# A change to a kernel

A Trainium2 kernel in Tile. Each change is traced through the code before it is run; then its result is given, and at the end why.

## The inputs

From the reference program:

~~~python
D_MODEL = 2048
BATCH = 1
SEQ = 256
DEPTH = 1
CHUNK = 64
D_MIX = D_MODEL
D_MLSTM = D_MIX // 2
MLSTM_HEADS = 4
MLSTM_HEAD_DIM = D_MLSTM // MLSTM_HEADS
D_RGLRU = D_MIX - D_MLSTM
RG_BLOCKS = 8
RG_BLOCK_DIM = D_RGLRU // RG_BLOCKS
CONV_WIDTH = 4
RG_C = 8.0
D_FF = 5632
FFN_WEIGHT = 0.5
ALPHA = float((2 * DEPTH) ** 0.25)
BETA = float((8 * DEPTH) ** -0.25)
LN_EPS = 1e-5
N_SUBLAYERS = 3
IN_COLS = 4 * D_MLSTM + 2 * MLSTM_HEADS + 2 * D_RGLRU
kernel_name = "hybrid_mlstm_rglru_macaron_block"
_drawn_inputs = setup_inputs
def setup_inputs(seed: int = 0) -> dict:
    key = jax.random.key(seed)
    ks = jax.random.split(key, 24)
    nrm = jax.random.normal
    f32 = jnp.float32
    x = nrm(ks[0], (BATCH, SEQ, D_MODEL), f32)
    c = nrm(ks[1], (BATCH, D_MODEL), f32)
    w_ada = nrm(ks[2], (DEPTH, D_MODEL, N_SUBLAYERS * 3 * D_MODEL), f32) * D_MODEL ** -0.5
    b_ada = 0.01 * nrm(ks[3], (DEPTH, N_SUBLAYERS * 3 * D_MODEL), f32)
    ffn1_w13 = nrm(ks[4], (DEPTH, D_MODEL, 2 * D_FF), f32) * D_MODEL ** -0.5
    ffn1_w2 = nrm(ks[5], (DEPTH, D_FF, D_MODEL), f32) * (D_FF ** -0.5 * BETA)
    w_in = nrm(ks[6], (DEPTH, D_MODEL, IN_COLS), f32) * D_MODEL ** -0.5
    f_start = 4 * D_MLSTM + MLSTM_HEADS
    b_in = 0.01 * nrm(ks[7], (DEPTH, IN_COLS), f32)
    b_in = b_in.at[:, f_start:f_start + MLSTM_HEADS].add(
        jnp.linspace(3.0, 6.0, MLSTM_HEADS, dtype=f32))
    mlstm_norm_g = 1.0 + 0.02 * nrm(ks[8], (DEPTH, MLSTM_HEADS, MLSTM_HEAD_DIM), f32)
    rg_conv_w = nrm(ks[9], (DEPTH, CONV_WIDTH, D_RGLRU), f32) * CONV_WIDTH ** -0.5
    rg_conv_b = 0.01 * nrm(ks[10], (DEPTH, D_RGLRU), f32)
    rg_wa = nrm(ks[11], (DEPTH, RG_BLOCKS, RG_BLOCK_DIM, RG_BLOCK_DIM), f32) * RG_BLOCK_DIM ** -0.5
    rg_ba = 0.01 * nrm(ks[12], (DEPTH, D_RGLRU), f32)
    rg_wx = nrm(ks[13], (DEPTH, RG_BLOCKS, RG_BLOCK_DIM, RG_BLOCK_DIM), f32) * RG_BLOCK_DIM ** -0.5
    rg_bx = 0.01 * nrm(ks[14], (DEPTH, D_RGLRU), f32)
    a_pow = jax.random.uniform(ks[15], (DEPTH, D_RGLRU), f32, 0.9, 0.999)
    p = a_pow ** (1.0 / RG_C)
    rg_lambda = jnp.log(p) - jnp.log1p(-p)
    w_out = nrm(ks[16], (DEPTH, D_MIX, D_MODEL), f32) * (D_MIX ** -0.5 * BETA)
    ffn2_w13 = nrm(ks[17], (DEPTH, D_MODEL, 2 * D_FF), f32) * D_MODEL ** -0.5
    ffn2_w2 = nrm(ks[18], (DEPTH, D_FF, D_MODEL), f32) * (D_FF ** -0.5 * BETA)
    ln_g = 1.0 + 0.02 * nrm(ks[19], (DEPTH, N_SUBLAYERS, D_MODEL), f32)
    ln_b = 0.01 * nrm(ks[20], (DEPTH, N_SUBLAYERS, D_MODEL), f32)
    return {"x": x, "c": c, "w_ada": w_ada, "b_ada": b_ada,
            "ffn1_w13": ffn1_w13, "ffn1_w2": ffn1_w2,
            "w_in": w_in, "b_in": b_in, "mlstm_norm_g": mlstm_norm_g,
            "rg_conv_w": rg_conv_w, "rg_conv_b": rg_conv_b,
            "rg_wa": rg_wa, "rg_ba": rg_ba, "rg_wx": rg_wx, "rg_bx": rg_bx,
            "rg_lambda": rg_lambda, "w_out": w_out,
            "ffn2_w13": ffn2_w13, "ffn2_w2": ffn2_w2,
            "ln_g": ln_g, "ln_b": ln_b}
def setup_inputs(seed=0):
    import zlib
    import numpy as np
    out = dict(_drawn_inputs(seed))
    spreads = {}
    factors = {'b_ada': 4.294,
     'mlstm_norm_g': 8.0,
     'rg_conv_b': 8.0,
     'rg_ba': 8.0,
     'rg_bx': 8.0,
     'ln_b': 2.912}
    for name, (base, spread) in spreads.items():
        noise = np.random.default_rng([zlib.crc32(name.encode()), seed]).standard_normal(out[name].shape)
        drawn = base * np.exp(spread * noise) if base else spread * noise
        out[name] = __import__('jax').numpy.asarray(drawn.astype(out[name].dtype))
    for name, factor in factors.items():
        out[name] = (out[name] * factor).astype(out[name].dtype)
    return out
~~~

## The kernel

This version passes the check below. Parts that the changes do not touch are left out, as marked.

~~~python
from contextlib import ExitStack, contextmanager
from functools import partial
from itertools import chain
import numpy as np
import concourse.bass as bass
import concourse.tile as tile
from concourse import mybir
from concourse._compat import with_exitstack
from concourse.masks import make_identity
F32 = mybir.dt.float32
F32R = mybir.dt.float32r
AF = mybir.ActivationFunctionType
ALU = mybir.AluOpType
P = 128
D = 2048
S = 256
KT = D // P
NT = S // P
DFF = 5632
NFF = DFF // P
H = 4
DH = 256
CW = 4
RG_C = 8.0
ALPHA = float(2.0 ** 0.25)
EPS = 1e-5
GRP = 8
STAGES = (2, 3, 4, 7)
RAMP = 32
EARLY = (0, 1, 2)
RAMP_RATE = (0.75, 0.67, 0.88, 0.6)
FFN1_RATE = 0.74
MIX_RATE = dict(o=1.2, x=0.8, g=0.4, v=0.4, k=1.25, q=0.5, heads=0.0, out=1.0)
FFN2_RATE = 0.58
MIXED = (2, 3, 4)
MOD_ACT = (3, 2)
SLOT = 2176
AFF = 1536
NORM_DVE = 1024
@with_exitstack
def block_kernel(ctx: ExitStack, tc: tile.TileContext, a: dict, out: bass.AP):
    nc = tc.nc
    cst = ctx.enter_context(tc.tile_pool(name="cst", bufs=1))
    big = ctx.enter_context(tc.tile_pool(name="big", bufs=1))
    wp = ctx.enter_context(tc.tile_pool(name="wp", bufs=1))
    psp = ctx.enter_context(tc.tile_pool(name="psp", bufs=8, space=bass.MemoryType.PSUM))
    sm = ctx.enter_context(tc.tile_pool(name="sm", bufs=4))
    ph = ctx.enter_context(tc.tile_pool(name="ph", bufs=1))
    dram = ctx.enter_context(tc.tile_pool(name="dram", bufs=1, space=bass.MemoryType.DRAM))
    def slot(name, dtype=F32):
        return ph.tile([P, SLOT], dtype, tag="slot", bufs=6, name=name)
    def spare():
        return [slot(w, F32R)[:, 0:2048] for w in ("sh", "sl")]
    def bank(name):
        return psp.tile([P, 512], F32, tag="ps", name=name)
    def raw_tile(name):
        return wp.tile([P, 2048], F32, tag="raw", bufs=4, name=name)
    credit = [0.0, 0.0]
    fine = [False]
    def load(src, name, into=None):
        tick()
        raw = raw_tile("r" + name)
        nc.sync.dma_start(raw, src)
        return raw, name, into
    def split(tile, act, low):
        raw, name, into = tile
        hi, lo = into() if into else [wp.tile([P, 2048], F32R, tag=w, bufs=3, name=w[0] + name) for w in ("hi", "lo")]
        step = 512 if fine[0] else 2048
        cols = [slice(c, c + step) for c in range(0, 2048, step)]
        for w in cols:
            act.copy(cut(hi, w), like(raw[:, w], hi))
        for w in cols:
            low.tensor_sub(cut(lo, w), like(raw[:, w], lo), cut(hi, w).bitcast(F32))
        return hi, lo
    def load_w(src, name, into=None):
        return split(load(src, name, into), nc.scalar, nc.vector)
    def cut(t, w):
        return t[:, w] if len(t.shape) == 2 else t[:, w.start // P:w.stop // P, :]
    def like(ap, t):
        return ap if len(t.shape) == 2 else ap.rearrange("p (a b) -> p a b", b=P)
    class Pinned:
        def __init__(self, engine):
            self.engine = engine
            self.last = None
        def __getattr__(self, op):
            def issue(*args, **kw):
                self.last = getattr(self.engine, op)(*args, **kw)
                tc.keep_in_program_order(self.last)
                return self.last
            return issue
    V, A, G, T = (Pinned(e) for e in (nc.vector, nc.scalar, nc.gpsimd, nc.tensor))
    marks = []
    @contextmanager
    def marked():
        with ExitStack() as stack:
            for m in marks:
                stack.enter_context(tc.issue_after(m))
            marks.clear()
            yield
    @contextmanager
    def behind():
        with ExitStack() as stack:
            for e in (V, A, G):
                stack.enter_context(tc.issue_after(e.last.ins))
            yield
    ident = cst.tile([P, P], F32, name="ident")
    make_identity(nc, ident)
    mhalf = cst.tile([P, 1], F32, name="mhalf")
    nc.gpsimd.memset(mhalf, -0.5)
    def rows_of(ps, col):
        for k in range(4):
            nc.tensor.transpose(ps[:, k * P:(k + 1) * P], col[:, k:k + 1].to_broadcast([P, P]), ident)
    scb = big.tile([P, D], F32, tag="scb", name="scb")
    sc = cst.tile([P, KT], F32, name="sc")
    nc.scalar.dma_start(sc, a["c"])
    nc.scalar.activation(sc, sc, AF.Silu)
    for n in range(4):
        ps = bank(f"pc{n}")
        rows_of(ps, sc[:, 4 * n:4 * n + 4])
        nc.scalar.copy(scb[:, n * 512:(n + 1) * 512], ps)
    x = big.tile([P, NT, D], F32, tag="x", name="x")
    u2 = big.tile([P, KT, 2, S], F32R, name="u2")
    uh, ul = u2[:, :, 0, :], u2[:, :, 1, :]
    badac = cst.tile([P, 3, 3, KT], F32, name="badac")
    adac = cst.tile([P, 3, 3, KT], F32, name="adac")
    modc = adac[:, :, 0:2, :]
    gate = big.tile([P, D], F32, tag="gate", name="gate")
    todo = list(enumerate(_ada_tiles()))
    def ada_tile(vec=nc.vector, raw=None):
        i, (s, j, kt) = todo.pop(0)
        if raw is None:
            raw = raw_tile(f"ada{i}")
        nc.sync.dma_start(raw, a["w_ada"][i])
        vec.tensor_tensor_reduce(raw, raw, scb, 1.0, badac[:, s, j, kt:kt + 1], ALU.mult, ALU.add,
                                       adac[:, s, j, kt:kt + 1])
    def ada_until(s, j, kt):
        while any(key == (s, j, kt) for _, key in todo):
            ada_tile()
    def tick():
        credit[0] += credit[1]
        while todo and credit[0] >= 1.0:
            credit[0] -= 1.0
            ada_tile()
    def gate_rows(s, weight):
        pt = bank(f"adag{s}")
        nc.tensor.transpose(pt[0:KT, 0:P], adac[:, s, 2, :], ident)
        row = sm.tile([KT, P], F32, tag="grow", bufs=1, name=f"grow{s}")
        nc.scalar.mul(row, pt[0:KT, 0:P], weight)
        line = dram.tile([1, D], F32, name=f"line{s}")
        nc.gpsimd.dma_start(line.rearrange("o (k p) -> (o k) p", p=P), row)
        nc.gpsimd.dma_start(gate, line.to_broadcast([P, D]))
    def rstd_of(var, name):
        v = sm.tile([P, 1], F32, tag="ve", name="ve" + name)
        nc.gpsimd.tensor_scalar_add(v, var, EPS)
        r = sm.tile([P, 1], F32, tag="rs", name="rs" + name)
        nc.gpsimd.tensor_tensor(r, v, mhalf, op=ALU.pow)
        return r
    def stats_of(src, name, vec=nc.vector):
        st = sm.tile([P, 4, 6], F32, tag="st", name="st" + name)
        for n in range(4):
            vec.bn_stats(st[:, n, :], src[:, n * 512:(n + 1) * 512])
        return st
    def aggr(st, name, vec=nc.vector):
        mv = sm.tile([P, 2], F32, tag="mv", name="mv" + name)
        vec.bn_aggr(mv, st.rearrange("p a b -> p (a b)"))
        return mv, rstd_of(mv[:, 1:2], name)
    def moments(st, nm, vec=nc.vector):
        mv, r = aggr(st, nm, vec)
        b = sm.tile([P, 1], F32, tag="nb", name="nb" + nm)
        nc.scalar.mul(b, mv[:, 0:1], -1.0)
        nc.scalar.activation(b, b, AF.Copy, scale=r)
        return mv, r, b
    def normed(st, t, n, nm, on_vector=0):
        mv, r, b = moments(st, nm)
        for k in range(0, D, 512):
            c = slice(k, k + 512)
            if k < on_vector:
                nc.vector.tensor_scalar(n[:, c], x[:, t, c], mv[:, 0:1], r, op0=ALU.subtract, op1=ALU.mult)
            else:
                nc.scalar.activation(n[:, c], x[:, t, c], AF.Identity, bias=b, scale=r)
    def modulate(s, ns, k0, k, act=nc.scalar, vec=nc.vector):
        for kt in range(k0, k0 + k, 2):
            w = min(2, k0 + k - kt)
            ps = bank(f"tu{s}_{kt}")
            for j in range(w):
# ... lines 186 to 188 left out
            u = sm.tile([P, 2, S], F32, tag="u", bufs=2, name=f"u{s}_{kt}")
            for j in range(w):
                act.activation(u[:, j, :], ps[:, j * S:(j + 1) * S], AF.Identity,
                                     bias=modc[:, s, 0, kt + j:kt + j + 1],
                                     scale=modc[:, s, 1, kt + j:kt + j + 1])
            act.copy(uh[:, kt:kt + w, :], u[:, 0:w, :])
            vec.tensor_sub(ul[:, kt:kt + w, :], u[:, 0:w, :], uh[:, kt:kt + w, :].bitcast(F32))
    def ln_rows(s):
        gb = []
        for w in ("ln_g", "ln_b"):
            r = raw_tile(f"{w}{s}")
            nc.sync.dma_start(r, a[w][s:s + 1, :].to_broadcast([P, D]))
            gb.append(r)
        return gb
    def stat_w(ps, hl, w0=0, k0=0, k=KT, first=True, last=True):
        hi, lo = hl
        for j in range(k):
            w = slice(w0 + j * P, w0 + (j + 1) * P)
            st = first and j == 0
            sp = last and j == k - 1
            nc.tensor.matmul(ps, hi[:, w], uh[:, k0 + j, :], start=st, stop=False)
            nc.tensor.matmul(ps, hi[:, w], ul[:, k0 + j, :], start=False, stop=False)
            nc.tensor.matmul(ps, lo[:, w], uh[:, k0 + j, :], start=False, stop=sp)
    def stat_u(ps, hl):
        hi, lo = hl
        ws = [slice(k * P, (k + 1) * P) for k in range(KT)]
        for k, w in enumerate(ws):
            nc.tensor.matmul(ps, hi[:, w], u2[:, k].rearrange("p w b -> p (w b)"), start=k == 0, stop=False)
        for k, w in enumerate(ws):
            nc.tensor.matmul(ps[:, 0:S], lo[:, w], uh[:, k, :], start=False, stop=k == KT - 1)
    def mov_t(ps, hl, acth, actl, k0, t, first, last, te=nc.tensor, part=slice(0, 512)):
        hi, lo = hl
        tk = slice(t * P, (t + 1) * P)
        for j in range(4):
            w = slice(j * 512 + part.start, j * 512 + part.stop)
            o = like(ps[:, part], hi)
            te.matmul(o, acth[:, k0 + j, tk], cut(hi, w), start=first and j == 0, stop=False)
            te.matmul(o, acth[:, k0 + j, tk], cut(lo, w), start=False, stop=False)
            mm = te.matmul(o, actl[:, k0 + j, tk], cut(hi, w), start=False, stop=last and j == 3)
        return mm
    pend = []
    def later(tiles, work):
        pend.append([tiles, work])
    def tile_done(mm):
        for p in pend:
            p[0] -= 1
        while pend and pend[0][0] <= 0:
            with tc.issue_after(mm.ins):
                pend.pop(0)[1]()
    def flush():
        while pend:
            pend.pop(0)[1]()
    def mov_w(pss, hl, acth, actl, k0, first, last):
        for t in range(NT):
            mm = mov_t(pss[t], hl, acth, actl, k0, t, first, last)
        tile_done(mm)
        return mm
    def half(t):
        return lambda: [u[:, :, t * P:(t + 1) * P] for u in (uh, ul)]
    def rows(k):
        return lambda: [u2[:, i:i + 4].rearrange("p a w b -> p (a w b)") for i in (k, k + 4)]
    def residual(s, t, n, y, sts):
        c = slice(n * 512, (n + 1) * 512)
        g = sm.tile([P, 512], F32, tag="gy", bufs=2, name=f"gy{s}{t}{n}")
        nc.vector.tensor_mul(g, y, gate[:, c])
        (nc.gpsimd if sts else nc.vector).tensor_add(x[:, t, c], x[:, t, c], g)
        if sts:
            nc.vector.bn_stats(sts[t][:, n, :], x[:, t, c])
    def scale_x():
        for t in range(NT):
            A.mul(x[:, t, :], x[:, t, :], ALPHA)
    def rstd_in_order(var, nm, sign=1.0):
        v = sm.tile([P, 1], F32, tag="ve", name="ve" + nm)
        G.tensor_scalar(v, var, sign, EPS, op0=ALU.mult, op1=ALU.add)
        r = sm.tile([P, 1], F32, tag="rs", name="rs" + nm)
        G.tensor_tensor(r, v, mhalf, op=ALU.pow)
        return r
    def boundary(s, ps, hls, order, mm, sts, following):
        cs = [slice(c, c + 512) for c in range(0, D, 512)]
        g, b = ln_rows(s)
        if following:
            tiles, nm = following
            fw = {k: load(tiles[k], f"{nm}{k}")[0] for k in (0, 1)}
            sbt = sm.tile([P, 2], F32, tag="sb", bufs=1, name=f"sb{s}")
            sb, sbs = sbt[:, 0:1], sbt[:, 1:2]
        def products(t):
            for n in order[t]:
                if (t, n) not in ps:
                    ps[t, n] = bank(f"tl{s}{t}{n}")
                for args in mm(ps[t, n], t, n):
                    yield args
        def take(t, n, part=slice(0, 512), i=None):
            gy = sm.tile([P, 512], F32, tag="gy", bufs=2, name=f"gy{s}{t}{n}")[:, part]
            c = slice(n * 512 + part.start, n * 512 + part.stop)
            V.tensor_mul(gy, ps[t, n][:, part], gate[:, c])
            yield
            V.tensor_add(x[:, t, c], x[:, t, c], gy)
            yield
            V.bn_stats(sts[t][:, n if i is None else i, :], x[:, t, c])
            yield
        def norm(t):
            mv = sm.tile([P, 2], F32, tag="mv", name=f"mvp{s}{t}")
            V.bn_aggr(mv, sts[t][:, 0:4 + (t and not following), :].rearrange("p a b -> p (a b)"))
            r = rstd_in_order(mv[:, 1:2], f"p{s}{t}")
            sq = sm.tile([P, 2, 4], F32, tag="sq", bufs=2, name=f"sq{s}{t}")
# ... lines 294 to 296 left out
            for n, c in enumerate(cs):
                if following:
                    V.scalar_tensor_tensor(x[:, t, c], x[:, t, c], r, b[:, c], op0=ALU.mult, op1=ALU.add,
                                           accum_out=sq[:, 0, n:n + 1])
                    junk = sm.tile([P, 512], F32, tag="u", bufs=2, name=f"junk{s}{t}{n}")
# ... lines 302 to 307 left out
            if following:
                tot = sm.tile([P, 4], F32, tag="tot", bufs=2, name=f"tot{s}{t}")
# ... lines 310 to 314 left out
                nm_ = sm.tile([P, 2], F32, tag="nb", name=f"nbn{s}{t}")
# ... lines 316 to 319 left out
        def n_of(t, n, k):
            m, r, nb = mrb[t]
            if k < 2:
                V.tensor_scalar(n[:, cs[k]], x[:, t, cs[k]], m, r, op0=ALU.add, op1=ALU.mult)
            else:
                A.activation(n[:, cs[k]], x[:, t, cs[k]], AF.Identity, bias=nb, scale=r)
        def turned(t, n, k):
            pt = bank(f"tu{s}{t}_{k}")
            for j in range(4):
                T.transpose(pt[:, j * P:(j + 1) * P], n[:, (4 * k + j) * P:(4 * k + j + 1) * P], ident)
            return pt
        def u_of(t, pt, k, u=None):
            whole = u is not None
            if not whole:
                u = sm.tile([P, 4, P], F32, tag="u", bufs=2, name=f"u{s}{t}_{k}")
            for j in range(4):
                h, m = (modc[:, s + 1, i, 4 * k + j:4 * k + j + 1] for i in range(2))
                if t and k == 0 and j > 1:
                    V.tensor_scalar(u[:, j, :], pt[:, j * P:(j + 1) * P], m, h, op0=ALU.mult, op1=ALU.add)
                else:
                    A.activation(u[:, j, :], pt[:, j * P:(j + 1) * P], AF.Identity, bias=h, scale=m)
            if not whole:
                split_u(t, u, k)
        def split_u(t, u, k):
            tk = slice(t * P, (t + 1) * P)
            A.copy(uh[:, 4 * k:4 * k + 4, tk], u)
            V.tensor_sub(ul[:, 4 * k:4 * k + 4, tk], u, uh[:, 4 * k:4 * k + 4, tk].bitcast(F32))
        def whole_t(ps, raw, u, k, js=range(4)):
            for j in js:
                T.matmul(ps, u[:, j, :], raw[:, cs[j]], start=k == 0 and j == 0, stop=k == 3 and j == 3)
        def high(k):
            hl[k] = [wp.tile([P, 2048], F32R, tag=w, bufs=3, name=f"{w[0]}{nm}{k}") for w in ("hi", "lo")]
            A.copy(hl[k][0], fw[k])
        def low(k, part=cs):
            for c in part:
                V.tensor_sub(hl[k][1][:, c], fw[k][:, c], hl[k][0][:, c].bitcast(F32))
        def takes(t, ns):
            for n in ns:
                yield from take(t, n)
        def run(steps, m=100):
            for _ in range(m):
                if next(steps, steps) is steps:
                    return
        mrb, pss, hl = {}, [], {}
# ... lines 364 to 452 left out
    def new_stats(s):
        return [sm.tile([P, 5, 6], F32, tag="sts", bufs=2, name=f"sts{s}{t}") for t in range(NT)]
    def ffn(s, w13, w2, start, following=None):
        nonlocal x, gate
        yacc = [slot(f"yacc{t}")[:, 0:D] for t in range(NT)]
        groups = [list(range(g, min(g + GRP, NFF))) for g in range(0, NFF, GRP)]
        hts = {}
        evac = []
        b0 = RAMP // 4 if start else 0
        sts = new_stats(s)
        def new_h(gi):
            hts[gi] = [slot(f"{w}{gi}", F32R)[:, 0:GRP * S].rearrange("p (a b) -> p a b", a=GRP) for w in ("hth", "htl")]
        def rows_block(b, pg=None, first=None):
            i = 8 * (b - b0)
            if pg is None:
                pg = [bank(f"fg{s}{b}{t}") for t in range(NT)]
                for k in range(4):
                    mov_w(pg, load_w(w13[i + k], f"fg{s}_{b}{k}"), uh, ul, k * 4, k == 0, k == 3)
            pv = [bank(f"fv{s}{b}{t}") for t in range(NT)]
            for k in range(4):
                if first and k == 0:
                    tile = first
                else:
                    tile = load(w13[i + 4 + k], f"fv{s}_{b}{k}")
                    with marked():
                        tile = split(tile, nc.scalar, nc.vector)
                mov_w(pv, tile, uh, ul, k * 4, k == 0, k == 3)
            if 4 * b // GRP not in hts:
                new_h(4 * b // GRP)
            gated(b, pg, pv)
        def gated(b, g, v, fresh=None):
            sg = []
            for t in range(NT):
                w = sm.tile([P, 512], F32, tag="u", bufs=2, name=f"sg{s}{b}{t}")
                nc.scalar.activation(w, g[t], AF.Silu)
                nc.vector.tensor_mul(w, w, v[t])
                sg.append(w)
            later(2, lambda: turn(b, sg, fresh))
        def turn(b, sg, fresh=None):
            if fresh is not None:
                new_h(fresh)
            hth, htl = hts[4 * b // GRP]
            i = 4 * b % GRP
            for t in range(NT):
# ... lines 497 to 500 left out
                ps = ps.rearrange("p (a b) -> p a b", a=4)
                nc.scalar.copy(hth[:, i:i + 4, tk], ps)
                nc.vector.tensor_sub(htl[:, i:i + 4, tk], ps, hth[:, i:i + 4, tk].bitcast(F32))
        units = RAMP // 2
        blocks = RAMP // 4
        room, sgs = {}, {}
        def rooms():
            extra = [slot(f"extra{i}")[:, 0:D] for i in range(2)]
            homes = [None, extra[0], extra[1], yacc[0], gate, yacc[1], x[:, 0, :], x[:, 1, :]]
            for b in range(1, blocks):
                q4 = [homes[b][:, 512 * i:512 * (i + 1)] for i in range(4)]
                room[2 * b], room[2 * b + 1] = q4[0:2], q4[2:4]
            return homes[2:4]
        def ramp(ns):
# ... lines 515 to 518 left out
            for st, k in enumerate(STAGES):
                credit[:] = 0.0, RAMP_RATE[st]
                first, last = st == 0, st == len(STAGES) - 1
                if last:
                    new_h(0)
                held = {}
                hls, ahead = ahead, {}
                def tile_of(i):
                    nonlocal n_w
                    if i not in hls:
                        hls[i] = load_w(a["w13_r"][n_w], f"ra{n_w}")
                        n_w += 1
                    return hls[i]
                def banks(q):
                    if q < 2:
                        if first:
                            kept[q] = [bank(f"kp{q}{t}") for t in range(NT)]
                        return kept[q]
                    return [bank(f"rp{st}_{q}{t}") for t in range(NT)]
                def products(q, pss, j0, nj):
                    a0, a1 = j0 == 0, j0 + nj == k
                    if q in kept:
                        a0, a1 = a0 and first, a1 and last
                    for j in range(j0, j0 + nj):
                        tile_of((q * k + j) // 4)
                    for t in range(NT):
                        tk = slice(t * P, (t + 1) * P)
                        for j in range(j0, j0 + nj):
                            hi, lo = tile_of((q * k + j) // 4)
                            w = slice((q * k + j) % 4 * 512, (q * k + j) % 4 * 512 + 512)
                            nc.tensor.matmul(pss[t], uh[:, k0 + j, tk], hi[:, w], start=a0 and j == j0, stop=False)
                            nc.tensor.matmul(pss[t], uh[:, k0 + j, tk], lo[:, w], start=False, stop=False)
                            mm = nc.tensor.matmul(pss[t], ul[:, k0 + j, tk], hi[:, w], start=False,
                                                  stop=a1 and j == j0 + nj - 1)
                    return mm
                if first:
# ... lines 555 to 567 left out
                for q in range(units):
                    if q == units - 2 and not last:
                        k1 = k0 + k
                        for i in range((q * k) // 4, units * k // 4):
# ... lines 572 to 576 left out
                    if q in held:
                        pss = held[q]
                        mm = products(q, pss, 1, k - 1)
                    else:
                        pss = banks(q)
                        mm = products(q, pss, 0, k)
                    tile_done(mm)
                    if q not in kept:
                        for ps, p in zip(pss, room[q]):
                            if first:
                                nc.scalar.copy(p, ps)
                            else:
                                nc.vector.tensor_add(p, p, ps)
                    if last and q % 2:
                        b = q // 2
                        g, v = (kept.get(i) or room[i] for i in (q - 1, q))
                        if b == 2:
                            gated(b, g, v, fresh=1)
                        elif b < 4:
                            gated(b, g, v)
                        else:
                            sgs[b] = room[9] if b == 5 else g
                            for t in range(NT):
                                nc.scalar.activation(sgs[b][t], g[t], AF.Silu)
                                nc.vector.tensor_mul(sgs[b][t], sgs[b][t], v[t])
                k0 += k
        def g1(gi):
            grp = groups[gi]
            if start and gi in (2, 3):
                new_h(gi)
                b = 2 * gi
                later(1, lambda: turn(b, sgs[b]))
                later(3, lambda: turn(b + 1, sgs[b + 1]))
                if gi == 3:
                    later(3, fetch)
                return
            for b in range(grp[0] // 4, grp[-1] // 4 + 1):
                if b or start:
                    rows_block(b)
        def fetch():
            with tc.issue_after(evac[-1].ins):
                nc.scalar.dma_start(bq, a["b_s"])
                nc.scalar.dma_start(rgp, a["rgp"])
            for t in range(NT):
                nc.scalar.dma_start(x[:, t, :], a["x"][t * P:(t + 1) * P, :])
            scale_x()
        def g2(gi):
            grp = groups[gi]
            hth, htl = hts[gi]
            nk = len(grp) // 4
            for n in range(4):
                c = slice(n * 512, (n + 1) * 512)
# ... lines 629 to 632 left out
                          k == 0, k == nk - 1)
                for t in range(NT):
                    if gi == 0:
                        evac.append(nc.scalar.copy(yacc[t][:, c], pss[t]))
                    else:
                        nc.vector.tensor_add(yacc[t][:, c], yacc[t][:, c], pss[t])
        def w2_tile(gi, n, k, pss):
            hth, htl = hts[gi]
            kg = 2 * gi + k
            if k == 0:
                pss[n] = [bank(f"py{gi}_{n}_{t}") for t in range(NT)]
            mov_w(pss[n], load_w(w2[kg * 4 + n], f"w2{s}_{kg}_{n}"), hth, htl, k * 4, k == 0, k == 1)
            if k:
                c = slice(n * 512, (n + 1) * 512)
                for t in range(NT):
                    nc.vector.tensor_add(yacc[t][:, c], yacc[t][:, c], pss[n][t])
        parts = []
        def token_sums():
            home = big.tile([P, 2, KT, P], F32R, tag="x", name="sums")
            ah = raw_tile("usum").rearrange("p (k b) -> p k b", k=8)
            nc.vector.tensor_add(ah, uh[:, 0:8, :].bitcast(F32), ul[:, 0:8, :].bitcast(F32))
            a11, a12, a21, a22 = (ah[:, k:k + 4, t * P:(t + 1) * P] for t in range(NT) for k in (0, 4))
            ss = raw_tile("ssum").rearrange("p (k b) -> p k b", k=KT)
            s1, s2, s3, s4 = (ss[:, 4 * i:4 * i + 4, :] for i in range(4))
            nc.vector.tensor_add(s1, a21, a22)
            nc.vector.tensor_sub(s2, s1, a11)
            nc.vector.tensor_sub(s3, a11, a21)
            nc.vector.tensor_sub(s4, a12, s2)
            sh, sl = home[:, 0], home[:, 1]
            nc.scalar.copy(sh, ss)
            nc.vector.tensor_sub(sl, ss, sh.bitcast(F32))
            parts[:] = sh, sl
        held = {}
        def fetch_w(b, j):
            tag = {0: "scb", 1: "gate"}.get(j)
            nm = f"b{b}_{j}"
            t = big.tile([P, 2048], F32, tag=tag, name=nm) if tag else raw_tile(nm)
            nc.sync.dma_start(t, w13[8 * b + (0, 4, 1, 5)[j]])
            held[b, j] = t
        def mixed(b, ws, more):
            sh, sl = parts
            r = [held.pop((b, j)) for j in range(4)]
            def parted(j, nm):
                return split((r[j], f"{nm}{s}_{b}", None), nc.scalar, nc.vector)
            def product(ps, hl, acth, actl, k0, t, first, last):
                tile_done(mov_t(ps, hl, acth, actl, k0, t, first, last))
            def plain(pss, k, at, first, last):
                tile_k = load_w(w13[8 * b + at + k], f"f{s}_{b}{at}{k}")
                for t in range(NT):
                    mm = mov_t(pss[t], tile_k, uh, ul, 4 * k, t, first[t], last[t])
                tile_done(mm)
            def part_bank(nm):
                return bank(f"{nm}{s}_{b}")
            def half_tile(tag, nm):
                return sm.tile([P, 512], F32, tag=tag, bufs=2, name=f"{nm}{s}{b}")
            sub = nc.vector.tensor_sub
            add = nc.vector.tensor_add
            p1 = part_bank("m1")
            product(p1, parted(0, "q1"), uh, ul, 0, 0, True, True)
            next(ws)()
            g = [part_bank("fg0"), part_bank("fg1")]
            v = [part_bank("fv0"), None]
            product(g[0], parted(2, "q2"), uh, ul, 4, 0, True, False)
            plain(g, 2, 0, (False, True), (False, False))
            product(v[0], parted(3, "q3"), sh, sl, 12, 0, True, False)
            sub(r[0], r[1], r[0])
            sub(r[1], r[3], r[1])
            sub(r[3], r[3], r[0])
            w0 = half_tile("u", "wa")
            nc.scalar.copy(w0, p1)
            next(ws)()
            p6 = part_bank("m6")
            product(p6, parted(3, "q6"), sh, sl, 4, 0, True, True)
            z0 = half_tile("gy", "za")
            add(z0, w0, p6)
            plain(g, 3, 0, (False, False), (True, False))
            sub(r[2], r[2], r[3])
            if more:
                fetch_w(b + 1, 3)
            p7 = part_bank("m7")
            product(p7, parted(1, "q7"), sh, sl, 8, 0, True, True)
            z1 = half_tile("gy", "zb")
            add(z1, z0, p7)
            next(ws)()
            if more:
                fetch_w(b + 1, 1)
            p5 = part_bank("m5")
            product(p5, parted(0, "q5"), sh, sl, 0, 0, True, True)
            add(z0, z0, p5)
            add(w0, w0, g[0])
            nc.scalar.activation(w0, w0, AF.Silu)
            next(ws)()
            if more:
                fetch_w(b + 1, 0)
            product(g[1], parted(2, "q4"), uh, ul, 4, 1, False, True)
            w1 = half_tile("u", "wb")
            add(w1, z1, g[1])
            nc.scalar.activation(w1, w1, AF.Silu)
            add(z1, z1, p5)
            v[1] = part_bank("fv1")
            plain(v, 2, 4, (False, True), (False, False))
            if more:
                fetch_w(b + 1, 2)
            plain(v, 3, 4, (False, False), (True, True))
            for t, (w, z) in enumerate(((w0, z0), (w1, z1))):
                add(z, z, v[t])
                nc.vector.tensor_mul(w, w, z)
            if 4 * b // GRP not in hts:
                new_h(4 * b // GRP)
            later(3, lambda: turn(b, [w0, w1]))
        ps_last = {}
        behind_t = []
        def g2_kept(gi):
            hth, htl = hts[gi]
            for n in range(4):
                for t in range(NT):
                    ps_last[t, n] = bank(f"tl{s}{t}{n}")
            for k, n in ((0, 0), (1, 0), (0, 1), (1, 1), (0, 2), (0, 3), (1, 2), (1, 3)):
                hl = load_w(w2[(2 * gi + k) * 4 + n], f"w2{s}_{2 * gi + k}_{n}")
                if k and n > 1:
                    mov_t(ps_last[0, n], hl, hth, htl, k * 4, 0, False, False)
                    behind_t.append((n, hl))
                else:
                    mov_w([ps_last[t, n] for t in range(NT)], hl, hth, htl, k * 4, k == 0, False)
        done = 0
        if start is not None:
            ramp(start)
            credit[:] = 0.0, FFN1_RATE
            done = 2
            g2(0)
            flush()
        else:
            pg, first = nxt.pop()
            credit[:] = -4.0, FFN2_RATE
            rows_block(0, pg, first)
            xd = dram.tile([P, NT * D], F32, name="xd")
            nc.sync.dma_start(xd, x.rearrange("p t d -> p (t d)"))
        for gi in range(done, len(groups)):
            if not start and gi in MIXED:
                pss = {}
                ws = iter([partial(w2_tile, gi - 1, n, k, pss) for n in range(4) for k in range(2)])
                if gi == MIXED[0]:
                    ada_until(s, 2, KT - 1)
                    for j in (0, 2, 3, 1):
                        fetch_w(2 * gi, j)
                for b in (2 * gi, 2 * gi + 1):
                    mixed(b, ws, b < 2 * MIXED[-1] + 1)
                if gi == MIXED[-1]:
                    x = big.tile([P, NT, D], F32, tag="x", name="xb")
                    gate = big.tile([P, D], F32, tag="gate", name="gateb")
                    gate_rows(s, 0.5)
                    nc.sync.dma_start(x.rearrange("p t d -> p (t d)"), xd)
                    scale_x()
                    for t in range(NT):
                        for n in range(4):
                            residual(s, t, n, yacc[t][:, n * 512:(n + 1) * 512], None)
                continue
            g1(gi)
            if not start and gi == MIXED[0] - 1:
                token_sums()
            if gi == len(groups) - 2:
                ada_until(s, 2, KT - 1)
                gate_rows(s, 0.5)
            if gi == len(groups) - 1:
                g2_kept(gi - 1)
            elif gi:
                g2(gi - 1)
                if gi == len(groups) - 2:
                    for t in range(NT):
                        for n in range(4):
                            residual(s, t, n, yacc[t][:, n * 512:(n + 1) * 512], None)
        if following:
            ada_until(s + 1, 1, KT - 1)
        hth, htl = hts[len(groups) - 1]
        credit[:] = 0.0, 0.0
        fine[0] = True
        hls = [load_w(w2[(NFF // 4 - 1) * 4 + n], f"w2{s}l{n}", (spare, half(0), half(1), None)[n]) for n in range(4)]
        hth0, htl0 = hts[len(groups) - 2]
        def last_tile(ps, t, n):
            if t:
                for m, hl in behind_t:
                    yield ps_last[1, m], hl, hth0, htl0, 4, 1, False, False
                behind_t.clear()
            yield ps, hls[n], hth, htl, 0, t, False, True
        boundary(s, ps_last, hls, ((0, 1, 2, 3), (3, 0, 1, 2)), last_tile, sts, following)
    def log1p_exp_neg(dst, src, z, q):
        nc.vector.scalar_tensor_tensor(z, src, -1.0, src, op0=ALU.mult, op1=ALU.max)
        nc.scalar.activation(z, z, AF.Exp, scale=-1.0)
        nc.vector.tensor_scalar_add(q, z, 2.0)
        nc.vector.reciprocal(q, q)
        nc.vector.tensor_mul(z, z, q)
        nc.vector.tensor_mul(q, z, z)
        nc.vector.tensor_scalar_mul(dst, q, 1.0 / 17)
        for k in (15, 13, 11, 9, 7, 5, 3):
            nc.vector.scalar_tensor_tensor(dst, dst, 1.0 / k, q, op0=ALU.add, op1=ALU.mult)
        nc.vector.scalar_tensor_tensor(dst, dst, 1.0, z, op0=ALU.add, op1=ALU.mult)
        nc.vector.tensor_scalar_mul(dst, dst, 2.0)
    bq = cst.tile([P, 33], F32, name="bq")
    rgp = cst.tile([P, 8, 8], F32, name="rgp")
    spt = cst.tile([P, 5, 8], F32, name="spt")
    sp8, nsp8 = spt[:, 0, :], spt[:, 1, :]
    def softplus_lambda():
        lam = rgp[:, 7, :]
        log1p_exp_neg(sp8, lam, spt[:, 2, :], spt[:, 3, :])
        nc.vector.tensor_scalar(spt[:, 4, :], lam, -1.0, 0.0, op0=ALU.mult, op1=ALU.max)
        nc.vector.tensor_add(sp8, sp8, spt[:, 4, :])
        nc.vector.tensor_scalar_mul(sp8, sp8, RG_C)
        nc.vector.tensor_scalar_mul(nsp8, sp8, -1.0)
    def mixer(following):
        s = 1
        def v8(tile):
            return tile[:, 0:8 * S].rearrange("p (a b) -> p a b", a=8)
        def causal():
            nc.gpsimd.memset(msk, 0.0)
            nc.gpsimd.affine_select(out=msk, in_=msk, compare_op=ALU.is_ge, fill=-1e30, base=0,
                                    pattern=[[1, S]], channel_multiplier=-1)
        def proj(i0, n, dst, after=None):
            for i in range(n):
                ps = bank(f"pj{i0 + i}")
                stat_u(ps, load_w(a["w_s"][i0 + i], f"s{i0 + i}"))
                nc.scalar.activation(dst[:, i, -S:], ps[:, 0:S], AF.Identity, bias=bq[:, i0 + i:i0 + i + 1])
                nc.vector.tensor_add(dst[:, i, -S:], dst[:, i, -S:], ps[:, S:])
                if after and i in after:
                    after[i]()
        def brow(src, c, name):
            r = sm.tile([P, 512], F32, tag="gy", bufs=2, name=name)
            nc.scalar.dma_start(r, src[:, c].to_broadcast([P, 512]))
            return r
        for n in range(2):
            c = slice(n * 512, (n + 1) * 512)
            w = [a["w_vo"][8 + n * 4 + k] for k in range(4)]
            if n == 0:
                pss, first = nxt.pop()
                credit[:] = -4.0, MIX_RATE['o']
                og = slot("og")[:, 0:2048].rearrange("p (t d) -> p t d", t=NT)
            else:
                pss = [bank(f"po{n}{t}") for t in range(NT)]
                for k in range(4):
                    if k == 0:
                        tile = first
                    else:
                        tile = load(w[k], f"o{n}{k}")
                        with marked():
# ... lines 876 to 895 left out
        gcol = sm.tile([P, 48], F32, tag="gcol", bufs=1, name="gcol")[:, 0:8]
        emc = sm.tile([P, 8], F32, tag="emc", bufs=1, name="emc")
        def gates():
            nc.scalar.activation(ig, pif[0:4, :S], AF.Identity, bias=bq[0:4, 0:1])
            nc.scalar.activation(fg, pif[32:36, :S], AF.Identity, bias=bq[32:36, 0:1])
            log1p_exp_neg(lf, fg, z4, q4)
            nc.vector.scalar_tensor_tensor(lf, fg, 0.0, lf, op0=ALU.min, op1=ALU.subtract)
            nc.vector.tensor_tensor_scan(fc, ones, lf, 0.0, op0=ALU.mult, op1=ALU.add)
            nc.vector.tensor_sub(gs, ig, fc)
            nc.vector.tensor_tensor_scan(mx, ones, gs, 0.0, op0=ALU.mult, op1=ALU.max)
            nc.vector.tensor_scalar_mul(nmx, mx, -1.0)
            nc.vector.tensor_add(mt, fc, mx)
        def gate_cols():
            pcol = bank("pcol")
            for t in range(NT):
                T.transpose(pcol[:, t * 4:t * 4 + 4], gs[:, t * P:(t + 1) * P], ident[0:4, 0:4])
                T.transpose(pcol[:, 8 + t * 4:12 + t * 4], mt[:, t * P:(t + 1) * P], ident[0:4, 0:4])
            nc.vector.tensor_copy(gcol, pcol[:, 0:8])
            nc.scalar.activation(emc, pcol[:, 8:16], AF.Exp, scale=-1.0)
# ... lines 915 to 918 left out
        def conv():
            for n in range(8):
                nc.scalar.activation(xc[:, n, :], xr[:, n, 0:S], AF.Identity, bias=rgp[:, 4, n:n + 1],
                                     scale=rgp[:, 0, n:n + 1])
                for tap in range(1, CW):
                    nc.vector.scalar_tensor_tensor(xc[:, n, :], xr[:, n, tap:tap + S], rgp[:, tap, n:n + 1],
                                                   xc[:, n, :], op0=ALU.mult, op1=ALU.add)
        def rg_gates():
            wax = raw_tile("wax").rearrange("p (a b) -> p a b", a=16)
            nc.sync.dma_start(wax, a["wax"])
            for n in range(8):
                pr = bank(f"pr{n}")
                nc.tensor.matmul(pr[:, 0:S], wax[:, n, :], xc[:, n, :], start=True, stop=True)
                nc.tensor.matmul(pr[:, S:], wax[:, 8 + n, :], xc[:, n, :], start=True, stop=True)
                nc.scalar.activation(rr[:, n, :], pr[:, 0:S], AF.Sigmoid, bias=rgp[:, 5, n:n + 1])
                nc.scalar.activation(ii[:, n, :], pr[:, S:], AF.Sigmoid, bias=rgp[:, 6, n:n + 1])
        def recurrence():
            for n in range(0, 8, 2):
# ... lines 937 to 941 left out
                sq = sm.tile([P, 2, S], F32, tag="u", bufs=2, name=f"sq{n}")
# ... lines 943 to 949 left out
        def rg_out():
            for n in range(0, 8, 2):
                b = slice(n, n + 2)
                t2 = sm.tile([P, 2, S], F32, tag="u", bufs=2, name=f"t2{n}")
                nc.scalar.activation(t2, gg[:, b, :], AF.Square, scale=float(np.sqrt(0.044715)))
                nc.vector.scalar_tensor_tensor(t2, t2, 1.0, gg[:, b, :], op0=ALU.add, op1=ALU.mult)
                nc.scalar.activation(t2, t2, AF.Tanh, scale=float(np.sqrt(2.0 / np.pi)))
                nc.vector.scalar_tensor_tensor(t2, t2, 1.0, gg[:, b, :], op0=ALU.add, op1=ALU.mult)
                nc.vector.scalar_tensor_tensor(t2, t2, 0.5, hr[:, b, :], op0=ALU.mult, op1=ALU.mult)
                nc.scalar.copy(rh[:, b, :], t2)
                nc.vector.tensor_sub(rl[:, b, :], t2, rh[:, b, :].bitcast(F32))
        nc.gpsimd.memset(xr[:, :, 0:3], 0.0)
        credit[1] = MIX_RATE['x']
        proj(1, 8, xr, {1: gates})
        scale_x()
        causal()
        conv()
        credit[1] = MIX_RATE['g']
        proj(9, 8, gg, {3: rg_gates, 5: lambda: (gate_cols(), recurrence())})
        rh, rl = v8(slot("rh", F32R)), v8(slot("rl", F32R))
        rg_out()
        ada_until(1, 2, KT - 1)
        gate_rows(1, 1.0)
        credit[1] = MIX_RATE['v']
        v = slot("v")[:, 0:NT * H * (DH + 1)].rearrange("p (t h d) -> p t h d", t=NT, h=H)
        for n in range(2):
# ... lines 976 to 986 left out
        credit[1] = MIX_RATE['k']
# ... lines 988 to 1004 left out
        def head_out(h, dw):
            for t in range(NT):
# ... lines 1007 to 1011 left out
                rd = sm.tile([P, 1], F32, tag="rd", name="rd" + nm)
# ... lines 1013 to 1016 left out
                st = sm.tile([P, 6], F32, tag="hst", name="hst" + nm)
                nc.vector.bn_stats(st, pn[:, 0:DH])
                mv = sm.tile([P, 2], F32, tag="hmv", name="hmv" + nm)
                nc.vector.bn_aggr(mv, st)
                ve = sm.tile([P, 1], F32, tag="hve", name="hve" + nm)
# ... lines 1022 to 1027 left out
        def head_split(h):
            pt = bank(f"pt{h}")
            for j in range(2):
                for t in range(NT):
                    nc.tensor.transpose(pt[:, j * S + t * P:j * S + (t + 1) * P],
                                        og[:, t, h * DH + j * P:h * DH + (j + 1) * P], ident)
            pt = pt.rearrange("p (a b) -> p a b", a=2)
            dh = uh[:, 2 * h:2 * h + 2, :]
            nc.scalar.copy(dh, pt)
            nc.vector.tensor_sub(ul[:, 2 * h:2 * h + 2, :], pt, dh.bitcast(F32))
        sts = new_stats(s)
        pss = {}
        def out_tile(n, k, first, last):
            if first:
                pss[n] = [bank(f"pw{n}{t}") for t in range(NT)]
            ah, al = (uh, ul) if k < 2 else (rh, rl)
            mm = mov_w(pss[n], load_w(a["w_out"][k * 4 + n], f"wo{n}{k}"), ah, al, k % 2 * 4, first, last)
            if last:
                for t in range(NT):
                    residual(s, t, n, pss[n][t], sts)
            return mm
        dws = {}
        credit[1] = MIX_RATE['q']
        for h in range(H):
            qt_ = sm.tile([P, 2, S], F32, tag="u", bufs=2, name=f"qt{h}")
# ... lines 1053 to 1058 left out
        credit[1] = MIX_RATE['heads']
# ... lines 1060 to 1071 left out
        credit[1] = MIX_RATE['out']
# ... lines 1073 to 1088 left out
        def last(ps, t, n):
            if n == 2:
                for k in (0, 1):
                    yield ps, behind_t[k], uh, ul, k * 4, 1, False, k == 1
                return
            for i, k in enumerate(order[t]):
                ah, al = (uh, ul) if k < 2 else (rh, rl)
                yield ps, hls[k], ah, al, k % 2 * 4, t, i == 0, i == 3
# ... lines 1097 to 1107 left out
        def norm(c):
            for t in range(NT):
                mv, r, b = mom[t]
                nc.scalar.activation(n0[t][:, c], x[:, t, c], AF.Identity, bias=b, scale=r)
# ... lines 1112 to 1118 left out
def _ada_tiles():
    out = [(0, j, kt) for kt in range(KT) for j in range(2)] + [(0, 2, kt) for kt in range(KT)]
    out += [(1, j, kt) for kt in range(KT) for j in range(2)] + [(1, 2, kt) for kt in range(KT)]
    out += [(2, j, kt) for kt in range(KT) for j in range(2)] + [(2, 2, kt) for kt in range(KT)]
    return out
def _cols(w):
    k, n = w.shape
    return np.ascontiguousarray(w.reshape(k // P, P, n // P, P).transpose(2, 1, 0, 3)).reshape(n // P, P, k)
def _rows(w):
    k, n = w.shape
    return np.ascontiguousarray(w.reshape(k // 512, 4, P, n // 512, 512).transpose(0, 3, 2, 1, 4)).reshape(
        k // 512, n // 512, P, 2048)
def _chan(v):
    return np.ascontiguousarray(v.reshape(-1, P).T)
# ... lines 1133 to 1174 left out
def kernel(**inputs):
    import concourse.bacc as _bacc
    from concourse.bass_utils import run_bass_kernel_spmd as _run
    arrays = {f"in_{k}": v for k, v in _layout(**{k: np.asarray(v) for k, v in inputs.items()}).items()}
    nc = _bacc.Bacc("TRN2", target_bir_lowering=False, num_devices=1)
    aps = {k[3:]: nc.dram_tensor(k, v.shape, mybir.dt.from_np(v.dtype), kind="ExternalInput").ap()
           for k, v in arrays.items()}
    o = nc.dram_tensor("out_dram", (S, D), F32, kind="ExternalOutput").ap()
    with tile.TileContext(nc, schedule_with_timeline_sim=True) as tc:
        block_kernel(tc, aps, o)
    r = _run(nc, [arrays], core_ids=[0])
    return np.asarray(r.results[0]["out_dram"]).reshape(1, S, D)
~~~

## The check

Each version is built for the chip and then run in the instruction-level simulator with its race detector on. The run must end, and the outputs must be finite and agree with the reference within bounds. A version can fail by a data race, a semaphore race, a deadlock, NaN or inf, wrong values, a read of memory that it has not written, or a refusal by the build. The simulator fills memory that was never written with NaN and refuses most reads of bytes that still belong to an earlier tile. Tile gives a tile its slot at its first write; tiles of one tag take their slots in the order in which the code first writes them, while other ready work may be reordered; a deadlock over slots is found when the kernel is built.

## Change 1, to the kernel above

~~~diff
--- before.py
+++ after.py
@@ -29,10 +29,10 @@
 RAMP = 32
 EARLY = (0, 1, 2)
 RAMP_RATE = (0.75, 0.67, 0.88, 0.6)
-FFN1_RATE = 0.74
-MIX_RATE = dict(o=1.2, x=0.8, g=0.4, v=0.4, k=1.25, q=0.5, heads=0.0, out=1.0)
-FFN2_RATE = 0.58
-MIXED = (2, 3, 4)
+FFN1_RATE = 0.84
+MIX_RATE = dict(o=1.2, x=0.8, g=0.6, v=0.5, k=1.25, q=0.5, heads=0.0, out=1.3)
+FFN2_RATE = 0.4
+MIXED = {2: 4, 3: 4, 4: 4, 5: 4, 6: 4, 7: 4, 8: 3, 9: 3, 10: 2}
 MOD_ACT = (3, 2)
 SLOT = 2176
 AFF = 1536
@@ -645,7 +645,10 @@
             if k:
                 c = slice(n * 512, (n + 1) * 512)
                 for t in range(NT):
-                    nc.vector.tensor_add(yacc[t][:, c], yacc[t][:, c], pss[n][t])
+                    if gi:
+                        nc.vector.tensor_add(yacc[t][:, c], yacc[t][:, c], pss[n][t])
+                    else:
+                        nc.scalar.copy(yacc[t][:, c], pss[n][t])
         parts = []
         def token_sums():
             home = big.tile([P, 2, KT, P], F32R, tag="x", name="sums")
@@ -670,6 +673,10 @@
             nc.sync.dma_start(t, w13[8 * b + (0, 4, 1, 5)[j]])
             held[b, j] = t
         def mixed(b, ws, more):
+            fill = iter((0, 1, 1, 1) if MIXED[b] == 3 else (0, 1, 0, 1) if MIXED[b] == 2 else (1, 1, 1, 1))
+            def filler():
+                if next(fill):
+                    next(ws)()
             sh, sl = parts
             r = [held.pop((b, j)) for j in range(4)]
             def parted(j, nm):
@@ -689,7 +696,7 @@
             add = nc.vector.tensor_add
             p1 = part_bank("m1")
             product(p1, parted(0, "q1"), uh, ul, 0, 0, True, True)
-            next(ws)()
+            filler()
             g = [part_bank("fg0"), part_bank("fg1")]
             v = [part_bank("fv0"), None]
             product(g[0], parted(2, "q2"), uh, ul, 4, 0, True, False)
@@ -700,7 +707,7 @@
             sub(r[3], r[3], r[0])
             w0 = half_tile("u", "wa")
             nc.scalar.copy(w0, p1)
-            next(ws)()
+            filler()
             p6 = part_bank("m6")
             product(p6, parted(3, "q6"), sh, sl, 4, 0, True, True)
             z0 = half_tile("gy", "za")
@@ -713,7 +720,7 @@
             product(p7, parted(1, "q7"), sh, sl, 8, 0, True, True)
             z1 = half_tile("gy", "zb")
             add(z1, z0, p7)
-            next(ws)()
+            filler()
             if more:
                 fetch_w(b + 1, 1)
             p5 = part_bank("m5")
@@ -721,7 +728,7 @@
             add(z0, z0, p5)
             add(w0, w0, g[0])
             nc.scalar.activation(w0, w0, AF.Silu)
-            next(ws)()
+            filler()
             if more:
                 fetch_w(b + 1, 0)
             product(g[1], parted(2, "q4"), uh, ul, 4, 1, False, True)
@@ -763,32 +770,37 @@
             flush()
         else:
             pg, first = nxt.pop()
-            credit[:] = -4.0, FFN2_RATE
+            credit[:] = -1.0, FFN2_RATE
             rows_block(0, pg, first)
             xd = dram.tile([P, NT * D], F32, name="xd")
             nc.sync.dma_start(xd, x.rearrange("p t d -> p (t d)"))
+        ws = iter(())
+        def grp_at(gi):
+            return groups[gi][0] // 4, groups[gi][-1] // 4
         for gi in range(done, len(groups)):
-            if not start and gi in MIXED:
+            if not start and 2 * gi in MIXED:
                 pss = {}
-                ws = iter([partial(w2_tile, gi - 1, n, k, pss) for n in range(4) for k in range(2)])
-                if gi == MIXED[0]:
+                if gi < len(groups) - 1:
+                    ws = chain(ws, [partial(w2_tile, gi - 1, n, k, pss) for n in range(4) for k in range(2)])
+                if 2 * gi == min(MIXED):
                     ada_until(s, 2, KT - 1)
                     for j in (0, 2, 3, 1):
                         fetch_w(2 * gi, j)
-                for b in (2 * gi, 2 * gi + 1):
-                    mixed(b, ws, b < 2 * MIXED[-1] + 1)
-                if gi == MIXED[-1]:
+                for b in range(grp_at(gi)[0], grp_at(gi)[1] + 1):
+                    mixed(b, ws, b + 1 in MIXED)
+                if gi == len(groups) - 1:
                     x = big.tile([P, NT, D], F32, tag="x", name="xb")
                     gate = big.tile([P, D], F32, tag="gate", name="gateb")
                     gate_rows(s, 0.5)
                     nc.sync.dma_start(x.rearrange("p t d -> p (t d)"), xd)
                     scale_x()
                     for t in range(NT):
-                        for n in range(4):
-                            residual(s, t, n, yacc[t][:, n * 512:(n + 1) * 512], None)
+                        nc.vector.tensor_mul(yacc[t], yacc[t], gate)
+                        nc.vector.tensor_add(x[:, t, :], x[:, t, :], yacc[t])
+                    g2_kept(gi - 1)
                 continue
             g1(gi)
-            if not start and gi == MIXED[0] - 1:
+            if not start and 2 * gi + 2 == min(MIXED):
                 token_sums()
             if gi == len(groups) - 2:
                 ada_until(s, 2, KT - 1)
~~~

### Trace

1. The diff, hunk by hunk.
- Constants: new `FFN1_RATE`, `MIX_RATE`, `FFN2_RATE` (pace of `ada_tile`, tag "raw"); `MIXED` becomes a dict keyed by block 2..10.
- `w2_tile`: for `gi == 0`, ScalarE copies PSUM into `yacc[t][:, c]`.
- `mixed`: `filler()` replaces `next(ws)()` and skips some calls.
- `ffn` with `start is None`: credit starts at -1.0; `ws` is chained across groups; groups 1..5 are mixed; the reload of `x` and `gate` moves to `gi == 5`; the residual becomes whole-row `tensor_mul` and `tensor_add`; `g2_kept(4)` follows; `token_sums()` moves to `gi == 0`. Tags touched include "slot" (6), "ps" (8), "x", "gate", "scb", "raw", "u", "gy".

2. Groups. `NFF` = 44 and `GRP` = 8 give six groups; group 5 is chunks 40..43, so `grp_at(5)` = (10, 10). The second FFN runs: `rows_block(0)` before the loop, `gi = 0` runs `g1(0)` (block 1) and `token_sums()` since 2·0+2 = 2 = `min(MIXED)`; gi 1..5 cover blocks (2,3), (4,5), (6,7), (8,9), (10). `more` is false only for b = 10, so no fetch names block 11. The index `w13[8*10+5]` = 85 is below 88 tiles. The first FFN has `start` set and takes none of these branches.

3. Does `ws` run dry or keep leftovers? Supplied: 8 tiles for each of gi 1..4 = 32. Consumed: blocks 2..7 take 24, blocks 8 and 9 take 3 each, block 10 takes 2: 32. Group 3's tiles: block 8 runs (n0,k0), (n0,k1), (n1,k0); block 9 runs (n1,k1), (n2,k0), (n2,k1); block 10 runs (n3,k0), (n3,k1). `pss` is bound by `partial` to the dict made at gi = 4, so block 10 finds `pss[3]`. The count closes.

4. First write of `yacc`. `g2(0)` is no longer called, and group 0's `w2_tile` does `nc.scalar.copy(yacc[t][:, c], pss[n][t])` at k = 1 for n = 0..3 in blocks 2 and 3, covering all 2048 columns. Groups 1..3 add; groups 4 and 5 accumulate in `ps_last`. All 44 chunks reach the output, and the final adds of block 10 precede the residual.

5. Is `hts[gi-1]` written when its w2 tiles read it? `later(3, lambda: turn(b, [w0, w1]))` fires after three `tile_done` calls. Tile k = 0 reads chunks 0..3 (even block, turned a block earlier); k = 1 reads chunks 4..7 (odd block). In block 4 with fill (1,1,1,1): q1 is done 1, the first filler (k0) done 2, q2 done 3, so `turn(3)` is traced before the second filler (k1). In block 8 with fill (0,1,1,1): q1, q2, `plain(g, 2…)` make three, before any filler. For block 2, `later(2, …)` from block 1 fires at the end of the first filler, after a k0 read of chunks turned in block 1's run. Block 10's opening fires `turn(9)`, ahead of `g2_kept(4)`. `turn(10)` fires inside `g2_kept`: its first three tiles (0,0), (1,0), (0,1) go through `mov_w`. No read comes before its writer in the trace.

6. The "slot" tag, six buffers. Group pairs `hth/htl` take two each and `yacc` takes two. A slot is taken at first write. `hts[0]` is written in block 1 (2 slots), `yacc` at block 2's second filler (4), `hts[1]` at `turn(2)` in block 3 (6). `turn(4)` in block 5 needs `hts[0]` free: its last read was block 3. Likewise `hts[3]` in block 7 takes the slots of `hts[1]`, last read in block 5, and `hts[4]` in block 9 those of `hts[2]`, last read in block 7. `hts[5]` is written in `g2_kept` and needs `hts[3]`, last read at block 10's fourth filler position. `spare()` later needs two more: `yacc` is released by the residual before `g2_kept`. Each release is traced before the write that needs it.

7. The "ps" tag across the new carries. Block 8: p1 is freed by the copy to `w0`; g0, g1, v0 live (3); py n0 takes 2 (5) with k0 at the second position; p6 (6) freed by `add(z0…)`; p7; k1 frees py n0; p5; then py n1 takes 2 and stays open into block 9. End of block 8: g0, g1 are freed by the adds to `w0` and `w1`, v0 and v1 by the last adds. Block 9: py n1 (2), p1, turn banks (lines of `turn` left out; at most one per t by the loop), g0, g1, v0: at most 8 even with nothing freed, and p1's and the turn banks' readers depend on nothing later. The second filler closes n1; the third opens n2 (g1, g0, v0, 2 = 5), p5 makes 6, the fourth closes it. Block 10: n3 is open from the second to the fourth position beside g0, g1, v0, p6, p7, p5 in turn: at most 6 needed.

8. `turn(10)` inside `g2_kept`. Eight `ps_last` tiles are named, but when `turn(10)` fires only n = 0 and n = 1 have been written (4 banks). Its transpose banks fit, and are freed by copies into `hts[5]` before n = 2, 3 need the remaining four. Its inputs `w0`, `w1` fill tag "u" (2); between block 10 and that point the printed code makes only the "grow" tile and DRAM lines, so no "u" tile waits on them.

9. Tags "x", "gate", "scb" with one buffer. `sums` (tag "x") is first written in `token_sums` and needs the old `x` released: its last printed reader is the DMA to `xd`, traced before. `fetch_w(2, 0)` takes tag "scb", so `scb` must be finished: `ada_until(s, 2, KT - 1)` precedes it, and with `s + 1` as following sublayer 2 this key is the last of `_ada_tiles()`, so `todo` is empty and later `tick()` calls issue nothing. `fetch_w(2, 1)` takes tag "gate" after the mixer's `gate`, last read in the earlier boundary. `gateb` follows `b10_1`, last read by `parted(1, "q7")`; `xb` follows `sums`, last read by q5 of block 10. The dump is read back through a DRAM tile that Tile orders.

10. Raw pressure from the rates. Before block 2, about a dozen loads at 0.4 from -1.0 retire few ada tiles, and `ada_until` emits any that are left. Each takes a "raw" buffer released by its own `tensor_tensor_reduce`; `token_sums` has released its two by then. Are the modulation columns ready in time? `ada_until(s + 1, 1, KT - 1)` guards the first FFN. The mixer's matching lines are left out; its rates for g, v and out only rose, so more tiles are done there, not fewer.

11. New operands. `tensor_mul(yacc[t], yacc[t], gate)` and `tensor_add(x[:, t, :], …)` are [128, 2048] fp32 in SBUF, both from partition 0. `scale_x()` precedes them and reads the rebound `x`. The product is ALPHA·x + gate·y, with `take` adding gate times `ps_last`. The ScalarE copy reads one PSUM tile and follows the matmul with `stop` at k = 1. Block 10's Strassen operands depend on the host layout of `w13`; `fetch_w` takes tiles 0, 4, 1, 5 of the block, the same positions `rows_block` loads, and `_layout` is left out.

12. Weighing. No printed line shows a fault: the filler count balances at 32, and slots and banks are released ahead of need. The riskiest new access is the first write of `hts[5]` and the bank use by `turn(10)` inside `g2_kept`; it is closed by the order `(0, 0), (1, 0), (0, 1)` leaving four banks free and by `hts[3]` ending in block 10. A slot deadlock at build is the remaining risk. The forecast is a pass.

Verdict before the run: it passes the check (chance of passing: 75 in 100).

### Result

The version passed the check. It also gave the right result on a Trainium2 chip.

## Why change 1 passed

A near version read memory that it had not written, or went out of bounds:

~~~text
RuntimeError: Attempt to read data for sbuf tensor yacc0_8562 (id: 978) accessed memory that's potentially conflicting with
  - fg2_8281 (line 51, id: 936)
~~~

From that version to this one:

~~~diff
--- before.py
+++ after.py
@@ -646,5 +646,8 @@
                 c = slice(n * 512, (n + 1) * 512)
                 for t in range(NT):
-                    nc.vector.tensor_add(yacc[t][:, c], yacc[t][:, c], pss[n][t])
+                    if gi:
+                        nc.vector.tensor_add(yacc[t][:, c], yacc[t][:, c], pss[n][t])
+                    else:
+                        nc.scalar.copy(yacc[t][:, c], pss[n][t])
         parts = []
         def token_sums():
@@ -768,5 +771,5 @@
         else:
             pg, first = nxt.pop()
-            credit[:] = -4.0, FFN2_RATE
+            credit[:] = -1.0, FFN2_RATE
             rows_block(0, pg, first)
             xd = dram.tile([P, NT * D], F32, name="xd")
~~~

The weakest point was the first write of `yacc` in the second FFN. With `MIXED` starting at block 2, `gi = 1` takes the mixed branch and ends in `continue`, so `g2(0)` and its `nc.scalar.copy(yacc[t][:, c], pss[t])` are never reached there. Group 0's products now arrive through `w2_tile` with `gi` = 0. The line that keeps this right is `nc.scalar.copy(yacc[t][:, c], pss[n][t])` under `else`: at k = 1 for n = 0..3, in blocks 2 and 3, it writes 4 × 512 = 2048 columns of each `yacc[t]` before group 1 adds to them in block 4.

The near version kept `nc.vector.tensor_add(yacc[t][:, c], yacc[t][:, c], pss[n][t])` for every group. Its first instruction on `yacc[0]` read columns that nothing had written under that name, and the message names that read: `yacc0_8562` conflicting with `fg2_8281`, likely the slot's earlier holder. The rule comes from the check and the message: most reads of bytes that still belong to an earlier tile are refused, this one among them. In the original kernel the same add was safe because `MIXED` began at group 2, so `g2(0)` had copied first.

The filler calls also balance: 6·4 + 2·3 + 2 = 32 fillers meet 4·8 = 32 tiles. The chip run confirms the result separately.

The trace in hindsight. Step 4 decided it, by the cause that the near version shows. Step 5 is right in "a k0 read of chunks turned in block 1's run": `turn(0)` fires there. Also "`later(2, …)` from block 1 fires at the end of the first filler" is right: q1 is one `tile_done`, the filler the second. Step 7 is right in "at most 6 needed": g0, g1, v0, two n3 banks and p6 make 6, as stated. Step 8 is false in saying that the printed code "makes only the "grow" tile and DRAM lines" between block 10 and `turn(10)`: it also makes `xb`, `gateb`, the `adag` bank of `gate_rows`, the eight `ps_last` tiles and the "raw", "hi" and "lo" tiles of the w2 loads. None of these has tag "u", so its conclusion stands. Step 12 ranked `turn(10)` above the `yacc` write. Steps 7, 9, 10 and 11 rested on left-out lines (`turn`, `boundary`, the mixer, `_layout`). The result settles the slot deadlock doubt and block 10's layout.

To carry over. When a change reroutes the first group of an SBUF accumulation to another helper, check that every column of the accumulator is still given a plain write before it is first read, since the old copy may no longer be reached.
